# Transformer blocks with gated recurrence, attention, feed-forward and routed experts

A Trainium2 kernel in Tile, and a series of changes to it. Each change is traced through the code, then its result is given.

Weight units are loaded by DMA into pool tiles through `Stream`, and many operands are split into a high and a low F32R part so that several TensorE products stand for one fp32 product. TensorE accumulates in 512-column `ps` tiles, ScalarE and VectorE evacuate them, and `Side` holds generators whose work is traced some ticks later. In the expert stage `split_tokens` writes the tokens into `xrH` and leaves `low` calls that write `xrL`, `gathered` picks expert rows with a selection matrix, and sixteen rounds of two experts each are run and scattered back. `last_out` sums the last two rounds with the residual in PSUM, forms sums of squares and stores the normalised rows. Dependencies recorded from tile accesses order the engines, `keep_in_program_order` pins chosen instructions, and the pools limit live tiles to 8 `t4`, 6 `t2` and 8 `ps` slots.

## The inputs

The reference program's inputs, by name, type and shape:

~~~text
x: float32 [1, 256, 1024]
mix_norm: float32 [2, 1024]
ffn_norm: float32 [2, 1024]
final_norm: float32 [1024]
lru_w_in: float32 [1, 1024, 2048]
lru_b_in: float32 [1, 2048]
lru_conv_w: float32 [1, 4, 1024]
lru_conv_b: float32 [1, 1024]
lru_gate_w: float32 [1, 2, 4, 256, 256]
lru_gate_b: float32 [1, 2, 1024]
lru_lambda: float32 [1, 1024]
lru_w_out: float32 [1, 1024, 1024]
lru_b_out: float32 [1, 1024]
attn_w_qkv: float32 [1, 1024, 3072]
attn_w_o: float32 [1, 1024, 1024]
ffn_w_in: float32 [2, 1024, 5632]
ffn_w_out: float32 [2, 2816, 1024]
c_2: float32 [1, 1024]
w_ada_2: float32 [1, 1024, 6144]
b_ada_2: float32 [1, 6144]
norm1_g_2: float32 [1, 1024]
w_in_2: float32 [1, 1024, 5120]
lambda_q1_2: float32 [1, 64]
lambda_k1_2: float32 [1, 64]
lambda_q2_2: float32 [1, 64]
lambda_k2_2: float32 [1, 64]
diff_subln_g_2: float32 [1, 128]
w_proj_moba_2: float32 [1, 512, 1024]
w_proj_diff_2: float32 [1, 512, 1024]
w_out_2: float32 [1, 1024, 1024]
norm2_g_2: float32 [1, 1024]
w_group_2: float32 [1, 1024, 4]
b_group_2: float32 [1, 4]
w_expert_2: float32 [1, 1024, 32]
b_expert_2: float32 [1, 32]
w_gate_2: float32 [1, 32, 1024, 512]
w_up_2: float32 [1, 32, 1024, 512]
w_down_2: float32 [1, 32, 512, 1024]
final_g_2: float32 [1024]
~~~

## The kernel

This version passes the check below. Parts that the changes do not touch are left out, as marked.

~~~python
import functools
import math
from contextlib import ExitStack
import concourse.bass as bass
import concourse.tile as tile
from concourse import mybir
from concourse.bass import ds
from concourse._compat import with_exitstack
F32 = mybir.dt.float32
F32R = mybir.dt.float32r
AF = mybir.ActivationFunctionType
ALU = mybir.AluOpType
PSUM = bass.MemoryType.PSUM
P = 128
S = 256
D = 1024
NC_D = D // P
D_FF = 2816
EPS = 1e-6
BIG = 1e30
NE = 32
CAP = 64
FCH = [(0, 512), (512, 512), (1024, 512), (1536, 512), (2048, 384), (2432, 384)]
LAM_INIT = 0.8 - 0.6 * math.exp(0.0)
# ... lines 25 to 28 left out
RING = 17
ENDS = ((512, 768), (768, 1024))
AHEAD = 4
SPLIT_AHEAD = 4
PK = {}
# ... lines 34 to 41 left out
PK_W = _n
RW = {}
# ... lines 44 to 50 left out
RW_W = _n
CS = {"ident": (0, 128), "cos": (128, 128), "sin": (256, 128), "iota": (384, CAP + 1)}
CS_W = 384 + CAP + 1
CR = {n: (128 * i, 128) for i, n in enumerate(("ident", "negz", "negc", "ntri", "nones", "slow", "ones"))}
CR_W = 128 * len(CR)
class Halves:
    def __init__(self, parts):
        self.parts = parts
    def __getitem__(self, key):
        p, i, n = key
        return self.parts[i // 2][p, i % 2, n]
class Stream:
# ... lines 63 to 93 left out
    def pump(self, upto=None):
# ... lines 95 to 97 left out
        while self.pos < min(end, 2 * len(self.units)) and (upto is not None or n < self.most):
# ... lines 99 to 105 left out
            if half == 0:
                H, L = k.big(F32R, f"w{i}H"), k.big(F32R, f"w{i}L")
                self.parts[i] = tuple(x[:, : kc * cols].rearrange("p (k n) -> p k n", k=kc) for x in (H, L))
            mid = (kc + 1) // 2
            s = slice(0, mid) if half == 0 else slice(mid, kc)
            raw, (H, L) = self.raws[i][:, s, :], (x[:, s, :] for x in self.parts[i])
            if self.units[i][0] in self.gated:
                g = self.gated[self.units[i][0]][:, None, :].to_broadcast(list(raw.shape))
                nc.vector.tensor_tensor(raw, raw, g, op=ALU.mult)
            nc.scalar.copy(H, raw)
# ... lines 116 to 121 left out
    def take(self, name):
        i = self.done
        assert self.units[i][0] == name, (self.units[i][0], name)
        self.done += 1
        self.load(i + 1 + self.ahead)
        if not self.units[i][4]:
            return self.raws.pop(i)
        self.pump(2 * i + 2)
        return self.parts.pop(i)
class Side:
    def __init__(self, st):
        self.st, self.now, self.queue = st, 0, []
    def spawn(self, gen, delay=0):
        item = [self.now + delay, gen]
        self.queue.append(item)
        if delay == 0:
            self.step(item)
        return item
    def finish(self, *items):
        for item in items:
            if any(x is item for x in self.queue):
                self.queue = [x for x in self.queue if x is not item]
                for _ in item[1]:
                    pass
    def step(self, item):
        try:
            while item[0] <= self.now:
                item[0] = self.now + next(item[1])
        except StopIteration:
            self.queue = [x for x in self.queue if x is not item]
    def run(self):
        for item in list(self.queue):
            if item[0] <= self.now:
                self.step(item)
    def tick(self):
        self.now += 1
        self.st.pump()
        if self.st.plan:
            self.st.load(self.st.end // 2 + self.st.plan.pop(0))
        self.run()
    def flush(self):
        while self.queue:
            self.now = max(self.now + 1, min(x[0] for x in self.queue))
            self.run()
class Operand:
    def __init__(self, H, L, chunks):
        self.H, self.L = (x.rearrange("p (c t) -> p c t", c=chunks) for x in (H, L))
        self.parts = (self.H, self.L)
        self.late = {}
    def write_later(self, item, ts, cs):
        for t in ts:
            for c in cs:
                self.late[t, c] = item
    def need(self, side, ts, cs):
        for t in ts:
            for c in cs:
                item = self.late.pop((t, c), None)
                if item is not None:
                    side.finish(item)
class Kern:
    def __init__(self, ctx, tc, A):
        self.tc, self.nc, self.A = tc, tc.nc, A
        pool = lambda name, bufs=1, **kw: ctx.enter_context(tc.tile_pool(name=name, bufs=bufs, **kw))
        self.ringp = pool("ring", RING)
        self.one = pool("one", 1)
        self.t4p = pool("t4", 8)
        self.t2p = pool("t2", 6)
        self.smp = pool("sm", 6)
        self.psp = pool("ps", 8, space=PSUM)
        self.uid = 0
        self.pin = False
    def nm(self, s):
        self.uid += 1
        return f"{s}_{self.uid}"
    def big(self, dt, name):
        return self.ringp.tile([P, 2048], dt, tag="ring", name=self.nm(name))
    def t4(self, dt=F32, name="t4"):
        return self.t4p.tile([P, 1024], dt, tag="t4", name=self.nm(name))
    def t2(self, dt=F32, name="t2", tag="t2", bufs=None):
        w = 256 if tag == "sT" else 512
        return self.t2p.tile([P, w], dt, tag=tag, name=self.nm(name), bufs=bufs)
    def sm(self, w=1, name="sm", dt=F32, tag=None, bufs=None):
        return self.smp.tile([P, w], dt, tag=tag or f"sm{w}", name=self.nm(name), bufs=bufs)
    def ps(self, name="ps"):
        return self.psp.tile([P, 512], F32, tag="ps", name=self.nm(name))
    def mm(self, out, lhsT, rhs, start, stop, skip=False):
        self.pinned(self.nc.tensor.matmul(out, lhsT, rhs, start=start, stop=stop, skip_group_check=skip))
    def turn(self, out, src):
        self.pinned(self.nc.tensor.transpose(out, src, self.ident))
    def pinned(self, ins):
        if self.pin:
            self.tc.keep_in_program_order(ins)
    def mm3(self, out, lH, lL, rH, rL, start, stop):
        self.mm(out, lH, rH, start, False)
        self.mm(out, lH, rL, False, False)
        self.mm(out, lL, rH, False, stop)
    def pk(self, name, i=0, n=1):
        o, _ = PK[name]
        return self.pkt[:, o + i : o + i + n]
    def row(self, name, tile_):
        o, w = RW[name]
        self.nc.sync.dma_start(tile_, self.A["rows"][:, o : o + w].partition_broadcast(P))
    def sumsq(self, src, acc, scale=1.0 / 32):
        junk = self.t2(name="junk")
        self.nc.scalar.activation(junk[:, : src.shape[-1]], src, AF.Square, scale=scale, accum_out=acc)
    def rsqrt(self, parts, eps=EPS):
        nc = self.nc
        ms, r = self.sm(name="ms"), self.sm(name="rs", tag="rs")
        if parts.shape[-1] == 2:
            self.pinned(nc.vector.tensor_scalar(ms, parts[:, 0:1], parts[:, 1:2], eps, op0=ALU.add, op1=ALU.add))
        else:
            nc.vector.tensor_scalar(ms, parts, eps, None, op0=ALU.add)
        nc.gpsimd.tensor_tensor(r, ms, self.mhalf, op=ALU.pow)
        return r
    def rstd(self, src):
        ss = self.sm(2, name="ss")
        for h in range(2):
            self.sumsq(src[:, 512 * h : 512 * h + 512], ss[:, h : h + 1])
        return self.rsqrt(ss)
    def new_xT(self, name):
        return Operand(self.big(F32R, name + "H"), self.big(F32R, name + "L"), NC_D)
    def to_T(self, src, t, xT, g, bias=None, halves=(0, 1)):
        nc = self.nc
        H, L = xT.parts
        for b in halves:
            p = self.ps("pT")
            for i in range(4):
                c = b * 4 + i
                self.turn(p[:, i * P : (i + 1) * P], src[:, c * P : (c + 1) * P])
            for i in range(4):
                c = b * 4 + i
                pv = p[:, i * P : (i + 1) * P]
                hv, lv = H[:, c, t * P : (t + 1) * P], L[:, c, t * P : (t + 1) * P]
                nc.scalar.activation(hv, pv, AF.Copy, scale=g[:, c : c + 1])
                nc.vector.scalar_tensor_tensor(lv, pv, g[:, c : c + 1], hv.bitcast(F32), op0=ALU.mult, op1=ALU.subtract)
    def tok_mm(self, out, xT, cs, t, W, first, last):
        xT.need(self.side, [t], cs)
        (xH, xL), (WH, WL) = xT.parts, W
        n = len(cs)
        for i, c in enumerate(cs):
            s = slice(t * P, (t + 1) * P)
            self.mm3(out, xH[:, c, s], xL[:, c, s], WH[:, i, :], WL[:, i, :], first and i == 0, last and i == n - 1)
def weight_units(A):
    U = []
    def add(name, ap, kc, cols, hl=True):
        U.append((name, [(0, kc, ap)], kc, cols, hl))
    def rows(w, r0, nr, c0, ncol):
        return w[r0 : r0 + nr, c0 : c0 + ncol].rearrange("(k p) n -> p k n", p=P)
    w = A["lru_w_in"][0]
    gw = A["lru_gate_w"][0]
    def gates(n):
        srcs = [(2 * g, 2 * g + 2, gw[g, n].rearrange("(k p) d -> p k d", p=P)) for g in range(2)]
        U.append((f"lg{n}", srcs, 4, 256, False))
    for n in range(4):
        if n == 0:
            srcs = [(4 * h, 4 * h + 4, rows(w, 512 * h, 512, D, 256)) for h in range(2)]
            U.append(("lr0", srcs, 8, 256, True))
        else:
            add(f"lr{n}", rows(w, 0, D, D + 256 * n, 256), 8, 256)
        if n:
# ... lines 282 to 291 left out
    def mod(cb):
        for kh in range(2):
            add(f"ad{cb}{kh}", rows(ada, kh * 512, 512, cb * 512, 512), 4, 512, False)
    def ffn(l):
        wi, wo = A["ffn_w_in"][l], A["ffn_w_out"][l]
        def out(j):
            f0, fw = FCH[j]
            for nh in range(2):
                add(f"fo{l}{j}{nh}", rows(wo, f0, fw, nh * 512, 512), fw // P, 512)
        for j, (f0, fw) in enumerate(FCH):
            for gu in range(2):
                for kh in range(2):
# ... lines 304 to 336 left out
    def pair(name, q):
        return A[f"w_{name}_2"][0, 2 * q : 2 * q + 2]
    def into(name, q):
        for h in range(2):
            for j in range(2):
                add(f"{name}{q}{h}{j}", pair(name, q)[j].rearrange("(p c) n -> p c n", c=8)[:, 4 * h : 4 * h + 4, :], 4, 512, False)
    def out_of(q):
        for h in range(2):
            for j in range(2):
                add(f"down{q}{h}{j}", pair("down", q)[j].rearrange("(p c) n -> p c n", c=4)[:, 2 * h : 2 * h + 2, :], 2, 1024, False)
    last = nq - 1
    def by_rows(name, q):
        for u in range(4):
            src = pair(name, q).rearrange("j (p c) n -> p j c n", c=8)[:, :, 2 * u : 2 * u + 2, :].rearrange("p j i n -> p j (i n)")
            add(f"{name}{q}{u}", src, 2, 1024, False)
    for q in range(nq):
# ... lines 353 to 366 left out
def two_blocks_kernel(ctx, tc, A, out, stop=None):
# ... lines 368 to 372 left out
    cst = k.one.tile([P, CS_W], F32, tag="cst", name="cst")
    con = lambda name: cst[:, CS[name][0] : CS[name][0] + CS[name][1]]
    k.ident = con("ident")
    k.pkt = k.one.tile([P, PK_W], F32, tag="pk", name="pkt")
    xres = k.one.tile([P, 2, D], F32, tag="xres", name="xres")
# ... lines 378 to 383 left out
    k.mhalf = k.one.tile([P, 1], F32, tag="mhalf", name="mhalf")
# ... lines 385 to 388 left out
    def warm0(n):
        p = k.ps("warm")
        for i in range(n):
            k.mm(p, zero[:, 0:P], zero, True, True)
    def dump():
        for t in range(2):
            nc.sync.dma_start(out[0, t * P : (t + 1) * P, :], xres[:, t, :])
    def act_set(name):
        tc.keep_in_program_order(nc.scalar.preload_act_table_set(name))
    def feat_mm(W, kc, f, mov):
        p = k.ps("pf")
        o = p[:, 0:256]
        (WH, WL), (mH, mL) = W, mov
        for i in range(kc):
            s = slice(f * P, (f + 1) * P)
            k.mm3(o, WH[:, i, s], WL[:, i, s], mH[:, i, :], mL[:, i, :], i == 0, i == kc - 1)
        return o
    def x_mm(W, f):
        xT.need(side, range(2), range(8))
        return feat_mm(W, 8, f, xT.parts)
    def tok_block(names, xT, cols, each, tfirst=False):
# ... lines 410 to 420 left out
        for kh in range(2):
            W = st.take(names[kh])
# ... lines 423 to 429 left out
    def out_proj(prefix, yT, each, fine=False):
        acc = [[None, None], [None, None]]
        for nh in range(2):
            W = st.take(f"{prefix}0{nh}")
# ... lines 434 to 458 left out
    def add_res(t, nh, p):
        s = slice(nh * 512, (nh + 1) * 512)
        nc.vector.tensor_tensor(xres[:, t, s], p, xres[:, t, s], op=ALU.add)
# ... lines 462 to 471 left out
            def later():
                k.to_T(xres[:, t, :], t, xT, g, halves=(nh,))
                yield 0
# ... lines 475 to 496 left out
    V = nc.gpsimd
# ... lines 498 to 515 left out
    def rec_block(n):
        W = st.take(f"lr{n}")
# ... lines 518 to 558 left out
    PD = (4,3,2,1)
    yT = k.new_xT("y")
    def gelu_block(n, os=None):
        W = st.take(f"lu{n}") if os is None else None
# ... lines 563 to 567 left out
            def product(c=c, gl=gl):
                side.finish(recur)
                h = hall[:, c * 256 : (c + 1) * 256]
                nc.vector.tensor_tensor(gl, gl, h, op=ALU.mult)
                nc.scalar.copy(yT.H[:, c, :], gl)
                nc.vector.tensor_tensor(yT.L[:, c, :], gl, yT.H[:, c, :].bitcast(F32), op=ALU.subtract)
                yield 0
# ... lines 575 to 578 left out
    cr = k.one.tile([P, CR_W], F32R, tag="cr", name="cr")
# ... lines 580 to 607 left out
    csil = k.one.tile([P, 8], F32, tag="csil", name="csil")
# ... lines 609 to 611 left out
    modT = k.one.tile([P, 48], F32, tag="modT", name="modT")
    modP = k.one.tile([P, 16], F32, tag="modP", name="modP")
    gates = {}
    for name, cb in (("g1", 4), ("g2", 10)):
        gates[name] = k.one.tile([P, D], F32, tag=name, name=name) if name == "g2" else k.t4(name=name)
# ... lines 617 to 649 left out
    def modulate(cb):
        spawn(modulation(cb, [st.take(f"ad{cb}{kh}") for kh in range(2)]), 1)
    def ffn(l, xT, rs, each):
# ... lines 653 to 655 left out
        def out_chunk(j):
            h = hT.pop(j)
            n = FCH[j][1] // P
            for nh in range(2):
                W = st.take(f"fo{l}{j}{nh}")
# ... lines 661 to 678 left out
            def gate(t, p):
                sg[t] = k.t2(name="sg")
                nc.scalar.activation(sg[t][:, :fw], p[:, :fw], AF.Silu, scale=rs[t])
            def up(t, p):
                h = sg[t][:, :fw]
                nc.vector.scalar_tensor_tensor(h, p[:, :fw], rs[t], h, op0=ALU.mult, op1=ALU.mult)
                hT[j].write_later(spawn(hidden_T(j, t, h), 2), [t], range(fw // P))
# ... lines 686 to 709 left out
    def token_factors():
        pr = k.ps("rbc")
        for t in range(2):
            dg = k.t2(name="dg")[:, 0:P]
            nc.vector.tensor_scalar(dg, k.ident, rs[t], None, op0=ALU.mult)
            k.mm(pr[:, t * P : (t + 1) * P], conr("nones").bitcast(F32), dg, t == 0, t == 1, True)
        nc.vector.tensor_scalar(rbc, pr[:, 0:256], -1.0, None, op0=ALU.mult)
        yield 0
    def v_block(nh):
        def each(t, p):
            nc.scalar.activation(vt[:, t, nh * 512 : (nh + 1) * 512], p, AF.Copy, scale=rs[t])
            if nh == 0 and t == 1:
                spawn(token_factors())
        tok_block([f"av{nh}{kh}" for kh in range(2)], xT, 512, each, tfirst=nh == 0)
    oT = k.new_xT("o")
    def add_mask(z, name):
        o = z.rearrange("p (a b) -> p a b", a=2)[:, :, 0:P]
        nc.vector.tensor_tensor(o, o, conr(name).bitcast(F32)[:, None, :].to_broadcast([P, 2, P]), op=ALU.add)
# ... lines 728 to 766 left out
    def qk_group(g):
        qk2 = k.t4(name="qk").rearrange("p (i f t) -> p i f t", i=2, f=2)
        for qk in range(2):
            W = st.take(f"aq{g}{qk}")
            for f in range(2):
                o = x_mm(W, f)
                nc.vector.scalar_tensor_tensor(qk2[:, qk, f, :], o, 0.125 if qk == 0 else 1.0, rbc, op0=ALU.mult, op1=ALU.mult)
                tick()
        for f in range(2):
            oT.write_later(spawn(head_pair(2 * g + f, qk2[:, 0, f, :], qk2[:, 1, f, :]), 1 + 2 * f), range(2), [2 * g + f])
# ... lines 777 to 788 left out
    geff = [None, *(k.one.tile([P, 8], F32, tag=f"geff{i}", name=f"geff{i}") for i in (1, 2))]
    geffP, shP = k.one.tile([P, 8], F32, tag="geffP", name="geffP"), modP[:, 0:8]
# ... lines 791 to 795 left out
    def between_blocks(t, nh, p):
# ... lines 797 to 826 left out
        def later():
            for hb in range(2):
                to_T_mod(xn, t, xTb, geff[1], modT[:, 0:8], hb)
            yield 1
            tc.keep_in_program_order(nc.gpsimd.tensor_tensor(rr[:, 1:2], mh, k.mhalf, op=ALU.pow))
            nc.gpsimd.tensor_scalar(xres[:, t, :], y, rr[:, 1:2], 1.0, op0=ALU.mult, op1=ALU.mult)
        xTb.write_later(spawn(later(), 2), [t], range(8))
    def to_T_mod(src, t, xT, g, b, hb):
        p = k.ps("pT")
        for i in range(4):
# ... lines 837 to 857 left out
    nlam = k.one.tile([P, 1], F32, tag="nlam", name="nlam")
    sub_g = k.one.tile([P, 128], F32, tag="subg", name="subg")
# ... lines 860 to 873 left out
    qk_late = {"m": [], "d": []}
    def rotated(name, dst, scale, tfirst=True):
        def each(t, p):
            pv = p.rearrange("p (h d) -> p h d", h=8)
# ... lines 878 to 883 left out
            def later():
                pT = k.ps("rT")
                for i in range(4):
                    nc.tensor.transpose(pT[:, i * P : (i + 1) * P], rot[:, i * P : (i + 1) * P], k.ident)
                nc.scalar.activation(dst[:, :, t * P : (t + 1) * P], pT.rearrange("p (c t) -> p c t", c=4), AF.Copy, scale=scale)
                yield 0
            qk_late[name[1]].append(spawn(later(), 4))
        tok_block([f"b{name}{kh}" for kh in range(2)], xT, 512, each, tfirst)
    def values(name, v):
        tok_block([f"b{name}{kh}" for kh in range(2)], xT, 512, lambda t, p: nc.scalar.copy(v[:, t, :], p))
    SEG = ((0, 128), (128, 384))
# ... lines 895 to 913 left out
    def weights_T(e):
        pT = k.ps("wT")
        for i in range(3):
            nc.tensor.transpose(pT[:, i * P : (i + 1) * P], e[:, i * P : (i + 1) * P], k.ident)
        w = k.t2(name="wT")
        nc.scalar.copy(w[:, 0:384], pT[:, 0:384])
        return w
# ... lines 921 to 987 left out
    def proj(name, nh, o, each):
        W = st.take(f"p{name}{nh}")
        for t in range(2):
            p = k.ps("y")
            k.tok_mm(p, o, range(4), t, W, True, True)
            each(t, p)
            tick()
    def merged_T(nh, t, m):
        pT = k.ps("mT")
        for i in range(4):
            k.turn(pT[:, i * P : (i + 1) * P], m[:, i * P : (i + 1) * P])
        pv = pT.rearrange("p (c t) -> p c t", c=4)
        hv, lv = (x[:, 4 * nh : 4 * nh + 4, t * P : (t + 1) * P] for x in mT.parts)
        nc.scalar.activation(hv, pv, AF.Copy, scale=0.5)
        nc.vector.scalar_tensor_tensor(lv, pv, 0.5, hv.bitcast(F32), op0=ALU.mult, op1=ALU.subtract)
        yield 0
    for nh in range(2):
        def moba_out(t, p):
            g = gate[f"gm{nh}"][:, t, :]
            nc.vector.scalar_tensor_tensor(g, g, 1.0, p, op0=ALU.add, op1=ALU.mult)
# ... lines 1008 to 1010 left out
        def diff_out(t, p):
            g, m = gate[f"gd{nh}"][:, t, :], gate[f"gm{nh}"][:, t, :]
            nc.vector.scalar_tensor_tensor(g, g, 1.0, p, op0=ALU.add, op1=ALU.mult)
            nc.vector.tensor_tensor(m, m, g, op=ALU.add)
            mT.write_later(spawn(merged_T(nh, t, m), 2), [t], range(4 * nh, 4 * nh + 4))
        proj("diff", nh, doT, diff_out)
    wr = k.one.tile([P, 8, 40], F32, tag="wr", name="wr")
    nc.sync.dma_start(wr, A["w_router"].rearrange("p (c n) -> p c n", c=8))
    br = k.one.tile([P, 40], F32, tag="br", name="br")
    k.row("b_router", br)
    xrH, xrL = ([k.t4(F32R, "xr" + n) for t in range(2)] for n in "HL")
    sh2 = modT[:, 24:32]
    rs2 = [None, None]
    def router_row():
        p = k.ps("shw")
        for c in range(8):
            k.mm(p[0:40, 0:1], wr[:, c, :], sh2[:, c : c + 1], c == 0, c == 7)
        col = k.sm(1, "shw")
        nc.vector.tensor_copy(col[0:40, :], p[0:40, 0:1])
        yield 1
# ... lines 1031 to 1035 left out
    lg = k.one.tile([P, 2, 40], F32, tag="lg", name="lg")
    routed = []
    def warm(n):
        if n:
            p = k.ps("warm")
            for i in range(n):
                k.mm(p, conr("ident"), cr[:, 0:512], True, True)
    rt = k.t2(name="rt")
    off = [0]
    def cut(*shape):
        n = math.prod(shape)
        v = rt[:, off[0] : off[0] + n]
        off[0] += n
        names = "abc"[: len(shape)]
        return v.rearrange(f"p ({' '.join(names)}) -> p {' '.join(names)}", **dict(zip(names, shape))) if len(shape) > 1 else v
    iota, iota1 = con("iota")[:, 0:32], con("iota")[:, 1 : CAP + 1]
    U32 = mybir.dt.uint32
    gu, eu = (k.one.tile([P, 2, 8], U32, tag=n, name=n) for n in ("gu", "eu"))
    gtop, etop, away, em = cut(2, 8), cut(2, 8), cut(2, 4), cut(2, 32)
    ar = k.one.tile([P, 2, 2, 32], F32R, tag="ar", name="ar")
    def route(t):
# ... lines 1057 to 1065 left out
        nc.vector.tensor_tensor(ar[:, :, t, :], iota[:, None, :].to_broadcast([P, 2, 32]), eu[:, t, 0:2, None].to_broadcast([P, 2, 32]), op=ALU.is_equal)
    lows = [None, None]
    inorder = tc.keep_in_program_order
    def turned_mix(t, c0, n):
        pT = k.ps("pT")
        for i in range(n):
            k.turn(pT[:, i * P : (i + 1) * P], xres[:, t, (c0 + i) * P : (c0 + i + 1) * P])
        hg, g = k.t2(name="hg"), geff[2][:, c0 : c0 + n]
        inorder(nc.vector.tensor_tensor(
            hg[:, 0 : n * P].rearrange("p (i t) -> p i t", i=n), pT[:, 0 : n * P].rearrange("p (i t) -> p i t", i=n),
            g[:, :, None].to_broadcast([P, n, P]), op=ALU.mult))
        return hg
    def logits_mm(t, c0, n, hg):
        for i in range(n):
            c = c0 + i
            k.mm(lT[t][:, 0:40], hg[:, i * P : (i + 1) * P], wr[:, c, :], c == 0, c == 7)
    def split_tokens(t, r):
        xn = k.t4(name="xn").rearrange("p (c n) -> p c n", c=8)
        xv = xres[:, t, :].rearrange("p (n c) -> p c n", c=8)
        hv, lv = (x[t].rearrange("p (c n) -> p c n", c=8) for x in (xrH, xrL))
        quarters = [slice(4 * h, 4 * h + 4) for h in range(2)]
        for c in quarters:
            inorder(nc.scalar.activation(xn[:, c], xv[:, c], AF.Copy, scale=r))
            inorder(nc.scalar.copy(hv[:, c], xn[:, c]))
        def low(c):
            inorder(nc.vector.tensor_tensor(lv[:, c], xn[:, c], hv[:, c].bitcast(F32), op=ALU.subtract))
        lows[t] = [functools.partial(low, c) for c in quarters]
    def logits(t, r):
        inorder(nc.vector.scalar_tensor_tensor(lg[:, t, :], lT[t][:, 0:40], r, br, op0=ALU.mult, op1=ALU.add))
        route(t)
    def after_mix(t, nh, p):
        if stop == "mix2":
            add_res(t, nh, p)
            return
        s = slice(nh * 512, (nh + 1) * 512)
        if nh == 0:
            ss2[t] = k.sm(2, "ss")
        if t == nh == 1:
            x = [xres[:, t, 512 + 256 * h : 768 + 256 * h] for h in range(2)]
            inorder(nc.vector.tensor_tensor(x[0], p[0], x[0], op=ALU.add))
            side.finish(*routed)
            inorder(nc.vector.tensor_tensor(x[1], p[1], x[1], op=ALU.add))
            k.sumsq(xres[:, t, s], ss2[t][:, 1:2])
            hg = [turned_mix(t, 4 + 2 * h, 2) for h in range(2)]
            warm(2)
            r = rs2[t] = k.rsqrt(ss2[t])
            for h in range(2):
                logits_mm(t, 4 + 2 * h, 2, hg[h])
            split_tokens(t, r)
            lows[0][1]()
            warm(9)
            logits(t, r)
            return
        add_res(t, nh, p)
        k.sumsq(xres[:, t, s], ss2[t][:, nh : nh + 1])
        if nh == 1:
            r = rs2[t] = k.rsqrt(ss2[t])
        def later():
            hg = turned_mix(t, 4 * nh, 4)
            if nh == 0:
                lT[t] = k.ps("lg")
            else:
                split_tokens(t, r)
            yield 1
            logits_mm(t, 4 * nh, 4, hg)
            if nh == 0:
                return
            logits(t, r)
            lows[0][0]()
        routed.append(spawn(later(), 2))
    k.pin = True
    out_proj("bo", mT, after_mix, True)
    if stop == "mix2":
        side.flush()
# ... lines 1140 to 1149 left out
    place, wto = (k.one.tile([P, 2, 32], F32, tag=n, name=n) for n in ("place", "wto"))
    tc.keep_in_program_order(nc.vector.tensor_tensor(both, arf[:, 0], arf[:, 1], op=ALU.add))
    lows[1][0]()
    nc.vector.scalar_tensor_tensor(place, p[:, 0:64].rearrange("p (t e) -> p t e", t=2), 1.0, both, op0=ALU.add, op1=ALU.mult)
    wtr = k.one.tile([P, 2, 2, 32], F32R, tag="wtr", name="wtr")
    k.one.tile([P, 8], F32, tag="pad", name="pad")
    n_over = k.one.tile([1, 1], mybir.dt.int32, tag="nover", name="n_over")
    def token_weights():
        ng, gs, ejunk, e1, den, w1 = cut(2), cut(2), cut(2, 4), cut(2), cut(2), cut(2)
        tc.keep_in_program_order(nc.vector.tensor_scalar(ng, gtop[:, :, 0], -1.0, None, op0=ALU.mult))
        for t in range(2):
            tc.keep_in_program_order(nc.scalar.activation(ejunk[:, t, :], lg[:, t, 0:4], AF.Exp, bias=ng[:, t : t + 1], accum_out=gs[:, t : t + 1]))
        tc.keep_in_program_order(nc.vector.tensor_tensor(e1, etop[:, :, 1], etop[:, :, 0], op=ALU.subtract))
        tc.keep_in_program_order(nc.scalar.activation(e1, e1, AF.Exp))
# ... lines 1164 to 1178 left out
    def selection(m):
        sel = k.t2(F32R, "sel", tag="sel", bufs=1).rearrange("p (t s) -> p t s", t=2)
        for t in range(2):
            nc.vector.tensor_tensor(
                sel[:, t].rearrange("p (e c) -> p e c", e=4), iota1[:, None, :].to_broadcast([P, 4, CAP]),
                place[:, t, 4 * m : 4 * m + 4, None].to_broadcast([P, 4, CAP]), op=ALU.is_equal)
        return sel
    def gathered(sel, half):
        xs = k.t4(name="xs").rearrange("p (c s) -> p c s", c=4)
        for c2 in range(2):
            p = k.ps("xs")
            for i in range(2):
                c = 4 * half + 2 * c2 + i
                n = 0
                for x in (xrH, xrL):
                    for t in range(2):
                        k.mm(p[:, i * 256 : (i + 1) * 256], x[t][:, c * P : (c + 1) * P], sel[:, t], i == 0 and n == 0, i == 1 and n == 3, True)
                        n += 1
            for i in range(2):
                c = 4 * half + 2 * c2 + i
                pv, o = p[:, i * 256 : (i + 1) * 256], xs[:, 2 * c2 + i, :]
                if i:
                    nc.scalar.activation(o, pv, AF.Identity, scale=geffP[:, c : c + 1], bias=shP[:, c : c + 1])
                else:
                    nc.vector.tensor_scalar(o, pv, geffP[:, c : c + 1], shP[:, c : c + 1], op0=ALU.mult, op1=ALU.add)
        return xs
    def places(q, sel):
        p = k.ps("sT")
        sq = [sel[:, t, (q % 2) * P : (q % 2 + 1) * P] for t in range(2)]
        for t in range(2):
            k.turn(p[:, t * P : (t + 1) * P], sq[t].bitcast(F32))
        n = 0
        for t in range(2):
            for h in range(2):
                k.mm(p[:, 256:258], sq[t], wtr[:, h, t, 2 * q : 2 * q + 2], False, n == 3, True)
                n += 1
        sT = k.t2(F32R, "sT", tag="sT", bufs=2)
        nc.vector.tensor_copy(sT[:, 0:256], p[:, 0:256])
        ws = k.sm(1, "wsl")
        for j in range(2):
            nc.vector.tensor_copy(ws[64 * j : 64 * j + 64, :], p[64 * j : 64 * j + 64, 256 + j : 257 + j])
        return sT, ws
    nq = NE // 2
    def rows_in(name, q, u, p):
        W, s0 = st.take(f"{name}{q}{u}"), (q % 2) * P
        for i in range(2):
            for j in range(2):
                c = 2 * u + i
                k.mm(p[64 * j : 64 * j + 64, :], xs[c // 4][:, c % 4, s0 + j * CAP : s0 + (j + 1) * CAP], W[:, j, i * 512 : (i + 1) * 512], c == 0, c == 7, True)
    def half_in(name, q, h, p):
        W = [st.take(f"{name}{q}{h}{j}") for j in range(2)]
        s0 = (q % 2) * P
        for i in range(4):
            for j in range(2):
                k.mm(p[64 * j : 64 * j + 64, :], xs[h][:, i, s0 + j * CAP : s0 + (j + 1) * CAP], W[j][:, i, :], h + i == 0, h * 4 + i == 7, True)
    def hidden_order(x):
        return x.rearrange("p (n c) -> p c n", c=4)
    def turned(hid):
        p = k.ps("hidT")
        for i in range(4):
            k.turn(p[:, i * P : (i + 1) * P], hid[:, i * P : (i + 1) * P])
        hT = k.t2(name="hidT")
        nc.vector.tensor_copy(hT, p)
        return hT
    def scaled(p, ws, nh):
        oH, oL = k.t2(F32R, "oH"), k.t2(F32R, "oL")
        nc.vector.scalar_tensor_tensor(p, p, ws, gates["g2"][:, nh * 512 : (nh + 1) * 512], op0=ALU.mult, op1=ALU.mult)
        nc.scalar.copy(oH, p)
        nc.vector.tensor_tensor(oL, p, oH.bitcast(F32), op=ALU.subtract)
        return oH, oL
    def down_products(q, hT, ws):
        pd = [k.ps("down") for nh in range(2)]
        for h in range(2):
            W = [st.take(f"down{q}{h}{j}") for j in range(2)]
# ... lines 1253 to 1257 left out
        return [scaled(pd[nh], ws, nh) for nh in range(2)]
    def scatter(nh, sT, part):
        oH, oL = part
        for t in range(2):
            p = k.ps("comb")
            k.mm(p, sT[:, t * P : (t + 1) * P], oH, True, False)
            k.mm(p, sT[:, t * P : (t + 1) * P], oL, False, True)
            add_res(t, nh, p)
    def final_diag():
        dg = k.t4(name="dg")
        nc.vector.tensor_tensor(
            dg.rearrange("p (i t) -> p i t", i=8), k.ident[:, None, :].to_broadcast([P, 8, P]),
            k.pk("final_g", 0, 8)[:, :, None].to_broadcast([P, 8, P]), op=ALU.mult)
        return dg
    def final_rows(dg):
        fg = k.t4(name="fg")
        for nh in range(2):
            p, s = k.ps("fg"), slice(nh * 512, (nh + 1) * 512)
            k.mm(p, conr("ones").bitcast(F32), dg[:, s], True, True)
            nc.scalar.copy(fg[:, s], p)
        return fg
    def last_out(q, hT, hid, fg, rows0, rows1):
        inorder = tc.keep_in_program_order
        (sT0, ws0), (sT, ws) = rows0, rows1
        halves = [slice(nh * 512, (nh + 1) * 512) for nh in range(2)]
        def down(pd, hT, W, c, n0, n1):
            nh = n0 // 512
            for j in range(2):
                k.mm(pd[nh][64 * j : 64 * j + 64, n0 - 512 * nh : n1 - 512 * nh], hT[:, c * P + 64 * j : c * P + 64 * j + 64], W[:, j, :], c == 0, c == 3, True)
        pd = [k.ps("down") for nh in range(2)]
        for c in range(4):
            W = st.take(f"down{q - 1}{c}")
# ... lines 1290 to 1295 left out
        pd = [k.ps("down") for x in parts15]
        sums = [[None, None], [None, None]]
        def onto(t, nh, x, sT, o, start, stop):
            k.mm(sums[t][nh][:, x], sT[:, t * P : (t + 1) * P], o, start, stop, True)
        def part(i, W, c, w0=0):
            c0, c1 = parts15[i]
            for j in range(2):
                k.mm(pd[i][64 * j : 64 * j + 64, 0 : c1 - c0], hT1[:, c * P + 64 * j : c * P + 64 * j + 64], W[:, j, c0 - w0 : c1 - w0], c == 0, c == 3, True)
        full = slice(0, 512)
        for nh in range(2):
            W = st.take(f"down{q}{'AB'[nh]}")
            for i in range(2):
                part(0, W[:, 2 * i : 2 * i + 2, :], 2 * nh + i)
            for t in range(2):
                p = sums[t][nh] = k.ps("sum")
                for n, o in enumerate(parts[nh]):
                    onto(t, nh, full, sT0, o, n == 0, n == 1)
                inorder(nc.vector.tensor_tensor(p, p, xres[:, t, halves[nh]], op=ALU.add))
        left = scaled(pd[0], ws, 0)
        W = st.take(f"down{q}C")
        for c in range(2):
            for i in (1, 2):
                part(i, W[:, 2 * c : 2 * c + 2, :], c, 512)
        W = st.take(f"down{q}D")
        for i in (1, 2):
            part(i, W, 2, 512)
        right = []
        for i, (c0, c1) in enumerate(ENDS):
            part(1 + i, st.take(f"down{q}E{i}"), 3, c0)
            p, n = pd[1 + i], c1 - c0
            oH, oL = k.t2(F32R, "oH")[:, 0:n], k.t2(F32R, "oL")[:, 0:n]
            inorder(nc.vector.scalar_tensor_tensor(p[:, 0:n], p[:, 0:n], ws, gates["g2"][:, c0:c1], op0=ALU.mult, op1=ALU.mult))
            inorder(nc.scalar.copy(oH, p[:, 0:n]))
            inorder(nc.vector.tensor_tensor(oL, p[:, 0:n], oH.bitcast(F32), op=ALU.subtract))
            right.append((slice(c0 - 512, c1 - 512), (oH, oL)))
        ss = [k.sm(2, "ss") for t in range(2)]
        o1 = [k.t4(name="out") for t in range(2)]
        for n, o in enumerate(left):
            for t in range(2):
                onto(t, 0, full, sT, o, False, n == 1)
        for x, os in right:
            for n, o in enumerate(os):
                for t in range(2):
                    onto(t, 1, x, sT, o, False, n == 1)
        for nh in range(2):
            for t in range(2):
                k.sumsq(sums[t][nh], ss[t][:, nh : nh + 1])
        for t in range(2):
            inorder(nc.vector.tensor_tensor(o1[t][:, halves[0]], sums[t][0], fg[:, halves[0]], op=ALU.mult))
        rs = [k.rsqrt(ss[t]) for t in range(2)]
        for t in range(2):
            x, (s0, s1) = out[0, t * P : (t + 1) * P, :], halves
            nc.scalar.activation(o1[t][:, s0], o1[t][:, s0], AF.Copy, scale=rs[t])
            nc.scalar.dma_start(x[:, s0], o1[t][:, s0])
            inorder(nc.vector.scalar_tensor_tensor(o1[t][:, s1], sums[t][1], rs[t], fg[:, s1], op0=ALU.mult, op1=ALU.mult))
            nc.sync.dma_start(x[:, s1], o1[t][:, s1])
    def overflow():
        ctr = k.one.tile([P, 1], F32, tag="ctr", name="ctr")
        h2T = [k.t4(name="h2T").rearrange("p (c t) -> p c t", c=4) for i in range(2)]
        hT = k.t4(name="ohT").rearrange("p (c t) -> p c t", c=4)
        ow = k.t4(name="ow")
        hid, oh, y = [k.t2(name="ohid") for t in range(2)], k.t2(name="ooh")[:, 0:64], k.t2(name="oy")
        wc = k.sm(2, "owc")
        pT = k.ps("oT")
        po = [[k.ps("od") for nh in range(2)] for t in range(2)]
        nc.vector.memset(ctr, 0.0)
        for c in range(8):
            for t in range(2):
                for h, x in enumerate((xrH, xrL)):
                    k.mm(pT[:, t * P : (t + 1) * P], x[t][:, c * P : (c + 1) * P], conr("ident"), t == 0 and h == 0, t == 1 and h == 1, True)
            nc.vector.tensor_scalar(h2T[c // 4][:, c % 4, :], pT[:, 0:256], geffP[:, c : c + 1], shP[:, c : c + 1], op0=ALU.mult, op1=ALU.add)
        with tc.For_i(0, NE, 1) as e:
            def piece(w, k0, ncol):
                kc = 1024 // ncol
                t = ow.rearrange("p (k n) -> p k n", k=kc)
                src = A[w][0, ds(e, 1)].rearrange("one a b -> (one a) b")
                if kc == 2:
                    src = src.rearrange("(p c) n -> p c n", c=8)[:, k0 : k0 + 2, :]
                else:
                    src = src[k0 * P : (k0 + 1) * P, :].rearrange("(k p) n -> p k n", p=P)
                nc.gpsimd.dma_start(t, src)
                return t
            for n, name in enumerate(("w_gate_2", "w_up_2")):
                for kq in range(4):
                    W = piece(name, 2 * kq, 512)
# ... lines 1381 to 1385 left out
                nc.scalar.activation(hid[t], po[0][t], AF.Silu)
                nc.vector.tensor_tensor(hid[t], po[1][t], hid[t], op=ALU.mult)
            for t in range(2):
                for i in range(4):
                    k.turn(pT[:, i * P : (i + 1) * P], hid[t][:, i * P : (i + 1) * P])
                nc.vector.tensor_copy(hT[:, :, t * P : (t + 1) * P], pT.rearrange("p (c t) -> p c t", c=4))
            ohv = oh.rearrange("p (t e) -> p t e", t=2)
            nc.vector.tensor_scalar(oh[:, 0:32], iota, ctr, None, op0=ALU.is_equal)
            nc.vector.tensor_tensor(ohv[:, 1, :], ohv[:, 0, :], wto[:, 1, :], op=ALU.mult)
            nc.vector.tensor_tensor(ohv[:, 0, :], ohv[:, 0, :], wto[:, 0, :], op=ALU.mult)
            nc.vector.tensor_reduce(wc, ohv, axis=mybir.AxisListType.X, op=ALU.add)
            for c in range(4):
                W = piece("w_down_2", c, 1024)
                for t in range(2):
                    for nh in range(2):
                        k.mm(po[t][nh], hT[:, c, t * P : (t + 1) * P], W[:, 0, nh * 512 : (nh + 1) * 512], c == 0, c == 3)
            for t in range(2):
                for nh in range(2):
                    s = slice(nh * 512, (nh + 1) * 512)
                    x = xres[:, t, s]
                    nc.vector.scalar_tensor_tensor(y, po[t][nh], wc[:, t : t + 1], gates["g2"][:, s], op0=ALU.mult, op1=ALU.mult)
                    nc.vector.tensor_tensor(x, x, y, op=ALU.add)
            nc.vector.tensor_scalar(ctr, ctr, 1.0, None, op0=ALU.add)
    sel = selection(0)
    lows[1][1]()
    xs, nxt = [gathered(sel, 0)], []
    hid, rows_of, fg = None, {}, None
    for q in range(nq):
        p = k.ps("gate")
        hT = None
        if q == 0:
            for u in range(4):
                rows_in("gate", q, u, p)
                if u == 1:
                    xs.append(gathered(sel, 1))
                    token_weights()
        else:
            half_in("gate", q, 0, p)
            hT = turned(hid)
            half_in("gate", q, 1, p)
        hid = k.t2(name="hid")
        hv = hid.rearrange("p (c n) -> p c n", c=4)
        nc.scalar.activation(hv, hidden_order(p), AF.Silu)
        last = q == nq - 1
        if q and not last:
            sT, ws = rows_of.pop(q - 1)
            parts = down_products(q - 1, hT, ws)
            if q % 2 and q != 3:
                nxt.append(gathered(sel, 0))
        p = k.ps("up")
        if q:
            half_in("up", q, 0, p)
        else:
            for u in range(4):
                rows_in("up", q, u, p)
        if q == nq - 2:
            fg = final_rows(dg)
        if q and not last:
            scatter(0, sT, parts[0])
        if q:
            half_in("up", q, 1, p)
# ... lines 1447 to 1450 left out
        if q:
            scatter(1, sT, parts[1])
            parts = None
        if q == 3:
            xs = []
            ET = mybir.EngineType
            rv = nc.values_load(n_over[0:1, 0:1], engines=(ET.PE, ET.DVE, ET.Activation, ET.Pool, ET.SP), min_val=0, max_val=512)
            with tc.If(rv > 0):
                overflow()
            nxt.append(gathered(sel, 0))
        if q % 2 == 0:
            for i in (q, q + 1):
                rows_of[i] = places(i, sel)
            if q + 2 < nq:
                sel = selection(q // 2 + 1)
        else:
            nxt.append(gathered(sel, 1))
            xs, nxt = nxt, []
        if q == nq - 3:
            dg = final_diag()
_DIRECT = [
# ... lines 1472 to 1475 left out
def _arrays(inputs):
# ... lines 1477 to 1479 left out
    def feat(v):
        return np.reshape(v, (-1, P)).T
    def neighbours(v):
        return np.reshape(v, (-1, P, 8)).transpose(0, 2, 1).reshape(-1)
# ... lines 1484 to 1492 left out
    rowed = {
        "b_out": g["lru_b_out"][0], "final_norm": g["final_norm"], "g1": b[2048:3072], "g2": b[5120:6144],
        "subln": g["diff_subln_g_2"][0], "lq1": g["lambda_q1_2"][0],
        "lk1": g["lambda_k1_2"][0], "lq2": g["lambda_q2_2"][0], "lk2": g["lambda_k2_2"][0],
        "b_router": np.concatenate([g["b_group_2"][0], np.full(4, -3e38, np.float32), g["b_expert_2"][0]]),
    }
    got["rows"] = np.ascontiguousarray(np.concatenate([rowed[n] for n in RW])[None, :])
# ... lines 1500 to 1507 left out
    consts = {
# ... lines 1509 to 1511 left out
        "cos": two(cos, cos), "sin": two(-sin, sin), "iota": np.tile(np.arange(CAP + 1), (P, 1)), "ones": np.ones((P, P)),
# ... lines 1513 to 1516 left out
def kernel(**inputs):
# ... lines 1518 to 1522 left out
    for name, a in _arrays(inputs).items():
        arrays[f"in_{name}_dram"] = a
        A[name] = nc.dram_tensor(f"in_{name}_dram", a.shape, mybir.dt.from_np(a.dtype), kind="ExternalInput").ap()
    out = nc.dram_tensor("out_0_dram", (1, S, D), F32, kind="ExternalOutput").ap()
# ... lines 1527 to 1531 left out
~~~

## The check

Each version is built for the chip and then run in the instruction-level simulator with its race detector on. The run must end, and the outputs must be finite and agree with the reference within bounds. A version can fail by a data race (a PSUM bank conflict among them), a semaphore race, a deadlock, NaN or inf, wrong values, a read of memory that it has not written, or a refusal by the build. The simulator fills memory that was never written with NaN and refuses most reads of bytes that still belong to an earlier tile. Tile gives a tile its slot at its first write; tiles of one tag take their slots in the order in which the code first writes them, while other ready work may be reordered; a deadlock over slots is found when the kernel is built.

## Change 1, to the kernel above

~~~diff
--- before.py
+++ after.py
@@ -221,9 +221,9 @@
     def row(self, name, tile_):
         o, w = RW[name]
         self.nc.sync.dma_start(tile_, self.A["rows"][:, o : o + w].partition_broadcast(P))
-    def sumsq(self, src, acc, scale=1.0 / 32):
-        junk = self.t2(name="junk")
-        self.nc.scalar.activation(junk[:, : src.shape[-1]], src, AF.Square, scale=scale, accum_out=acc)
+    def sumsq(self, src, acc, scale=1.0 / 32, junk=None):
+        junk = self.t2(name="junk") if junk is None else junk
+        return self.nc.scalar.activation(junk[:, : src.shape[-1]], src, AF.Square, scale=scale, accum_out=acc)
     def rsqrt(self, parts, eps=EPS):
         nc = self.nc
         ms, r = self.sm(name="ms"), self.sm(name="rs", tag="rs")
@@ -1319,7 +1319,12 @@
         W = st.take(f"down{q}D")
         for i in (1, 2):
             part(i, W, 2, 512)
-        right = []
+        ss, right, junk = [k.sm(2, "ss") for t in range(2)], [], k.t4(name="junk")
+        for n, o in enumerate(left):
+            for t in range(2):
+                onto(t, 0, full, sT, o, False, n == 1)
+        for t in range(2):
+            inorder(k.sumsq(sums[t][0], ss[t][:, 0:1], junk=junk))
         for i, (c0, c1) in enumerate(ENDS):
             part(1 + i, st.take(f"down{q}E{i}"), 3, c0)
             p, n = pd[1 + i], c1 - c0
@@ -1328,18 +1333,13 @@
             inorder(nc.scalar.copy(oH, p[:, 0:n]))
             inorder(nc.vector.tensor_tensor(oL, p[:, 0:n], oH.bitcast(F32), op=ALU.subtract))
             right.append((slice(c0 - 512, c1 - 512), (oH, oL)))
-        ss = [k.sm(2, "ss") for t in range(2)]
         o1 = [k.t4(name="out") for t in range(2)]
-        for n, o in enumerate(left):
-            for t in range(2):
-                onto(t, 0, full, sT, o, False, n == 1)
         for x, os in right:
             for n, o in enumerate(os):
                 for t in range(2):
                     onto(t, 1, x, sT, o, False, n == 1)
-        for nh in range(2):
-            for t in range(2):
-                k.sumsq(sums[t][nh], ss[t][:, nh : nh + 1])
+        for t in range(2):
+            inorder(k.sumsq(sums[t][1], ss[t][:, 1:2], junk=junk))
         for t in range(2):
             inorder(nc.vector.tensor_tensor(o1[t][:, halves[0]], sums[t][0], fg[:, halves[0]], op=ALU.mult))
         rs = [k.rsqrt(ss[t]) for t in range(2)]
@@ -1407,8 +1407,9 @@
                     nc.vector.tensor_tensor(x, x, y, op=ALU.add)
             nc.vector.tensor_scalar(ctr, ctr, 1.0, None, op0=ALU.add)
     sel = selection(0)
+    lows[0][1]()
+    xs, nxt = [gathered(sel, 0)], []
     lows[1][1]()
-    xs, nxt = [gathered(sel, 0)], []
     hid, rows_of, fg = None, {}, None
     for q in range(nq):
         p = k.ps("gate")
~~~

In `last_out` the `left` products and their `sumsq` move ahead of the `ENDS` loop with a shared `t4` `junk`, and `gathered(sel, 0)` now stands between `lows[0][1]()` and `lows[1][1]()`. Two things are to be checked: whether `sums[t][0]` is complete when the early `sumsq` reads it, and whether both `xn` tiles hold their `t4` slots through their last reads without blocking `xs`.

`left = scaled(pd[0], ws, 0)` stands above the moved loop. Each `sums[t][0]` is opened by the `sT0` products, VectorE adds `xres` in place, and the two `left` products add with `start` False. The `right` products go to `sums[t][1]`, a separate 512-column tile. The early `sumsq` follows the `left` products and reads what they wrote, so the recorded dependency makes it wait for a complete sum. Each `ss` column gets one write, and `junk` is scratch.

`xrH` and `xrL` take four of eight `t4` slots. `split_tokens(1, r)` already writes its `xn` while the first `xn` still has reads to come, and both are held when `lows[1][0]()` first writes `xrL[1]`, which with the two `t4` tiles of `gate100` makes eight. The repeated `lows[0][1]()` stores the same difference again and is the last read of the first `xn`. It precedes `xs`, which can take that slot, so the count is eight again.

`gathered(sel, 0)` reads columns 0 to 511 only. `lows[1][1]()` then writes columns 512 to 1023 of `xrL[1]` and frees its `xn` before `gathered(sel, 1)` needs either.

Verdict: it passes the check.

Result: the version passed the check.

## Change 2, on top of change 1

~~~diff
--- before.py
+++ after.py
@@ -1112,7 +1112,6 @@
             for h in range(2):
                 logits_mm(t, 4 + 2 * h, 2, hg[h])
             split_tokens(t, r)
-            lows[0][1]()
             warm(9)
             logits(t, r)
             return
~~~

The call `lows[0][1]()` is removed from `after_mix`, leaving the one between `selection(0)` and `gathered(sel, 0)`. Two things are to be checked: whether all of `xrL[0]` is written before any `gathered` call that reads it, and whether the `xn` tile of `split_tokens(0, r)` can stay in its `t4` slot until that call without starving a later `t4` tile.

`lows[0][0]()` in `later` writes columns 0 to 511 of `xrL[0]`. The `lows[0][1]()` that stays, after `sel = selection(0)`, writes columns 512 to 1023. `gathered(sel, 0)` multiplies columns 0 to 511, and `gathered(sel, 1)`, traced at `q == 0` and `u == 1`, multiplies 512 to 1023. Both VectorE writes precede their TensorE reads in code, and the recorded dependency makes each matmul wait. The removed call stored the same `xn` minus `xrH` difference in the same columns, so no value changes.

In the version it starts from, the last VectorE read of the first `xn` is already the call after `selection(0)`. Removing the earlier read leaves the end of that tile where it was, so no `t4` slot is held longer.

`xs` follows that call and can take the freed slot: four `xrH` and `xrL` tiles, one `xn`, `xs` and the two `t4` tiles of `gate100` make eight of eight. `lows[1][1]()` frees the other `xn` ahead of the second `xs`, which again makes eight.

Verdict: it passes the check.

Result: the version passed the check.

## Change 3, on top of change 1

~~~diff
--- before.py
+++ after.py
@@ -1407,9 +1407,8 @@
                     nc.vector.tensor_tensor(x, x, y, op=ALU.add)
             nc.vector.tensor_scalar(ctr, ctr, 1.0, None, op0=ALU.add)
     sel = selection(0)
-    lows[0][1]()
+    lows[1][1]()
     xs, nxt = [gathered(sel, 0)], []
-    lows[1][1]()
     hid, rows_of, fg = None, {}, None
     for q in range(nq):
         p = k.ps("gate")
~~~

Before `gathered(sel, 0)` the call `lows[0][1]()` is replaced by `lows[1][1]()`, and the `lows[1][1]()` after it is dropped. Two things are to be checked: whether the second half of `xrL[0]` is still written by some remaining call before `gathered(sel, 1)` reads it, and whether both `xn` tiles are released in time for the `t4` tiles that follow.

`after_mix` keeps `lows[0][1]()` in its `t == nh == 1` branch, behind `split_tokens(t, r)`. That call runs `low` with `slice(4, 8)` on token block 0 and writes columns 512 to 1023 of `xrL[0]`. The call dropped here repeated the same subtraction on unchanged `xn` and `xrH`. `gathered(sel, 1)` is traced at `q == 0`, `u == 1`, far behind the write in code, and its TensorE reads depend on it. The second half of `xrL[1]` comes from `lows[1][1]()`, now ahead of both `gathered` calls, so every column read there is written.

The first `xn` now has its last read in `after_mix`, earlier than in the version it starts from. The second `xn` has its last read just before `gathered(sel, 0)`, also earlier.

When `xs` is first written, four `xrH` and `xrL` tiles, `xs` itself and the two tiles of `gate100` make seven of eight `t4` slots in this section, where the version it starts from had eight. The second `xs` makes eight, and no `xn` is still needed.

Verdict: it passes the check.

Result: the version passed the check.

## Change 4, to the kernel above

~~~diff
--- before.py
+++ after.py
@@ -1112,7 +1112,6 @@
             for h in range(2):
                 logits_mm(t, 4 + 2 * h, 2, hg[h])
             split_tokens(t, r)
-            lows[0][1]()
             warm(9)
             logits(t, r)
             return
@@ -1407,8 +1406,9 @@
                     nc.vector.tensor_tensor(x, x, y, op=ALU.add)
             nc.vector.tensor_scalar(ctr, ctr, 1.0, None, op0=ALU.add)
     sel = selection(0)
+    lows[0][1]()
+    xs, nxt = [gathered(sel, 0)], []
     lows[1][1]()
-    xs, nxt = [gathered(sel, 0)], []
     hid, rows_of, fg = None, {}, None
     for q in range(nq):
         p = k.ps("gate")
~~~

The call `lows[0][1]()` moves from `after_mix` to just before `gathered(sel, 0)`, and `lows[1][1]()` moves to just after it. Two things are to be checked: whether the second halves of `xrL[0]` and `xrL[1]` are written before `gathered(sel, 1)` reads them, and whether `xs` gets a `t4` slot while the `xn` tile for `lows[1][1]` is still held.

`lows[0][0]()` and `lows[1][0]()` write columns 0 to 511 of the two `xrL` tiles before `selection(0)`, and `gathered(sel, 0)` uses `c` from 0 to 3, which is that half. `lows[0][1]()` now stands just before it and `lows[1][1]()` just after it, and they write columns 512 to 1023. `gathered(sel, 1)`, with `c` from 4 to 7, is traced inside the loop at `q == 0`, `u == 1`. Both VectorE writes precede it in code, so its matmuls wait for both.

The `t4` tag has eight slots. `xrH` and `xrL` take four. In the kernel above, `split_tokens(1, r)` already writes the second `xn` before `lows[0][1]()` reads the first, which with the two `t4` tiles of `gate100` makes seven, as `lows[1][0]()` first writes `xrL[1]` later. With the call moved, the first `xn` is still held at that write, which makes eight.

Here `lows[0][1]()` is the last read of the first `xn`, and its operands are written long before. The next statement brings `xs`, which can take the slot just freed: eight with the second `xn`. `lows[1][1]()` frees that one before the second `xs`, so the count stays at eight and no wait closes a circle.

Verdict: it passes the check.

Result: the version passed the check.

## Change 5, to the kernel above

This one passes the check and is taken as given; a later change starts from it.

~~~diff
--- before.py
+++ after.py
@@ -221,9 +221,9 @@
     def row(self, name, tile_):
         o, w = RW[name]
         self.nc.sync.dma_start(tile_, self.A["rows"][:, o : o + w].partition_broadcast(P))
-    def sumsq(self, src, acc, scale=1.0 / 32):
-        junk = self.t2(name="junk")
-        self.nc.scalar.activation(junk[:, : src.shape[-1]], src, AF.Square, scale=scale, accum_out=acc)
+    def sumsq(self, src, acc, scale=1.0 / 32, junk=None):
+        junk = self.t2(name="junk") if junk is None else junk
+        return self.nc.scalar.activation(junk[:, : src.shape[-1]], src, AF.Square, scale=scale, accum_out=acc)
     def rsqrt(self, parts, eps=EPS):
         nc = self.nc
         ms, r = self.sm(name="ms"), self.sm(name="rs", tag="rs")
~~~

## Change 6, on top of change 3

~~~diff
--- before.py
+++ after.py
@@ -1338,8 +1338,9 @@
             for n, o in enumerate(os):
                 for t in range(2):
                     onto(t, 1, x, sT, o, False, n == 1)
-        for t in range(2):
-            inorder(k.sumsq(sums[t][1], ss[t][:, 1:2], junk=junk))
+        for nh in range(2):
+            for t in range(2):
+                k.sumsq(sums[t][nh], ss[t][:, nh : nh + 1])
         for t in range(2):
             inorder(nc.vector.tensor_tensor(o1[t][:, halves[0]], sums[t][0], fg[:, halves[0]], op=ALU.mult))
         rs = [k.rsqrt(ss[t]) for t in range(2)]
~~~

The late `sumsq` loop in `last_out` now covers both `nh`, without `inorder` and with default `junk` tiles, while the early `sumsq` of `sums[t][0]` remains. Two things are to be checked: whether `ss[t][:, 0:1]` holds one sum of squares after its second write, and whether each `junk` tile finds a free `t2` slot beside the `oH` and `oL` tiles.

The early `sumsq` writes `ss[t][:, 0:1]` from `sums[t][0]`, which already holds the `sT0` products, `xres` and `left`. The `right` products write `sums[t][1]`, so `sums[t][0]` is unchanged when the late loop reads it. Elsewhere `sumsq` fills fresh columns that no line clears, so `accum_out` stores a sum and does not add to the column. The second write therefore replaces the value by an equal one. `rsqrt` follows in code and waits for both writes of column 0 and the write of column 1.

`k.t2` gives each late `junk` a slot of the six-slot `t2` tag. The two `left` tiles have their last reads before `ENDS`. The two `ENDS` passes make four `oH` and `oL` tiles, whose readers are the `right` products ahead of the late loop.

Those products need no `junk`, so their four slots come free without it. Beside them two slots serve the first two `junk` tiles, and each `junk` is touched by its own activation alone and frees with it. The missing `inorder` removes a pin, while the recorded dependencies remain.

Verdict: it passes the check.

Result: the version passed the check.

## Change 7, on top of change 5

~~~diff
--- before.py
+++ after.py
@@ -1319,7 +1319,12 @@
         W = st.take(f"down{q}D")
         for i in (1, 2):
             part(i, W, 2, 512)
-        right = []
+        ss, right, junk = [k.sm(2, "ss") for t in range(2)], [], k.t4(name="junk")
+        for n, o in enumerate(left):
+            for t in range(2):
+                onto(t, 0, full, sT, o, False, n == 1)
+        for t in range(2):
+            inorder(k.sumsq(sums[t][0], ss[t][:, 0:1], junk=junk))
         for i, (c0, c1) in enumerate(ENDS):
             part(1 + i, st.take(f"down{q}E{i}"), 3, c0)
             p, n = pd[1 + i], c1 - c0
~~~

Ahead of the `ENDS` loop in `last_out` come new `ss` tiles, a `t4` `junk`, the `left` products and an ordered `sumsq` of `sums[t][0]`, with the later code kept. Two things are to be checked: whether the `ss` tiles that `rsqrt` reads have both columns written, and whether each `sums[t][0]` receives `left` exactly once.

The diff makes a first pair of `ss` tiles and writes their column 0 with the early `sumsq`. The kept line `ss = [k.sm(2, "ss") for t in range(2)]` then binds the name to a second pair. The kept loop over `nh` and `t` writes columns 0 and 1 of that pair, and `k.rsqrt(ss[t])` reads that pair. The first place holds.

Each `sums[t][0]` is opened by the `sT0` products, and VectorE adds `xres`. The new loop then adds the two `left` products with `start` False. After `ENDS` the kept loop issues the same products again, also with `start` False. The Trainium skill's PSUM page says that a matmul without the first flag adds where the written-bit is set, and that VectorE writes and the last flag leave the bits alone.

So `sums[t][0]` holds the `sT0` part, `xres` and twice `left`. Tokens placed with the last two experts get a doubled contribution in columns 0 to 511. The later `sumsq` squares it as well, so `rs[t]` rescales their whole rows wrongly.

Verdict: it gives wrong values.

Result: the version gave wrong values.

~~~text
output 0 (1, 256, 1024): relative error 7.457e-02 (under 2e-2 is asked for); farthest at (0, 57, 130): -18.65574073791504 for -10.791096687316895
~~~
